# A change to a kernel

A Trainium2 kernel in Tile. Each change is traced through the code before it is run; then its result is given, and at the end why.

## The inputs

From the reference program:

~~~python
D_MODEL = 1024
BATCH = 1
SEQ = 256
DEPTH = 1
N_MEM = 256
CONV_CH = D_MODEL
CONV_WIDTH = 31
N_HEADS = 8
HEAD_DIM = D_MODEL // N_HEADS
ATTN_W = N_HEADS * HEAD_DIM
IDX_HEADS = 8
IDX_DIM = 64
TOPK_MAX = 256
Q_BLOCK = 128
X_HEADS = 4
X_HEAD_DIM = 128
X_W = X_HEADS * X_HEAD_DIM
D_FF = 4 * D_MODEL
EPS = 1e-6
IN_SIZES = (CONV_CH, CONV_CH, ATTN_W, ATTN_W, ATTN_W, IDX_HEADS * IDX_DIM, IDX_DIM, IDX_HEADS, D_MODEL, D_MODEL)
IN_WIDTH = sum(IN_SIZES)
kernel_name = "hybrid_conformer_dsa_gated_block"
_drawn_inputs = setup_inputs
def setup_inputs(seed: int = 0) -> dict:
    key = jax.random.key(seed)
    ks = jax.random.split(key, 24)
    f32 = jnp.float32
    def w(k, shape, fan_in):
        return jax.random.normal(k, shape, f32) * (fan_in ** -0.5)
    def gain(k, shape):
        return 1.0 + 0.02 * jax.random.normal(k, shape, f32)
    def bias(k, shape):
        return 0.02 * jax.random.normal(k, shape, f32)
    return {
        "x": jax.random.normal(ks[0], (BATCH, SEQ, D_MODEL), f32),
        "mem": jax.random.normal(ks[1], (BATCH, N_MEM, D_MODEL), f32),
        "norm_mix_g": gain(ks[2], (DEPTH, D_MODEL)),
        "w_in": w(ks[3], (DEPTH, D_MODEL, IN_WIDTH), D_MODEL),
        "b_gate": bias(ks[4], (DEPTH, 2 * D_MODEL)),
        "conv_w": w(ks[5], (DEPTH, CONV_WIDTH, CONV_CH), CONV_WIDTH),
        "conv_b": bias(ks[6], (DEPTH, CONV_CH)),
        "conv_ln_g": gain(ks[7], (DEPTH, CONV_CH)),
        "conv_ln_b": bias(ks[8], (DEPTH, CONV_CH)),
        "w_conv_out": w(ks[9], (DEPTH, CONV_CH, D_MODEL), CONV_CH),
        "w_attn_out": w(ks[10], (DEPTH, ATTN_W, D_MODEL), ATTN_W),
        "w_mix_out": w(ks[11], (DEPTH, D_MODEL, D_MODEL), D_MODEL),
        "norm_x_g": gain(ks[12], (DEPTH, D_MODEL)),
        "norm_mem_g": gain(ks[13], (DEPTH, D_MODEL)),
        "wx_q": w(ks[14], (DEPTH, D_MODEL, X_W), D_MODEL),
        "wx_kv": w(ks[15], (DEPTH, D_MODEL, 2 * X_W), D_MODEL),
        "wx_o": w(ks[16], (DEPTH, X_W, D_MODEL), X_W),
        "norm_ffn_g": gain(ks[17], (DEPTH, D_MODEL)),
        "w_ff1": w(ks[18], (DEPTH, D_MODEL, D_FF), D_MODEL),
        "w_ff2": w(ks[19], (DEPTH, D_FF, D_MODEL), D_FF),
        "norm_final_g": gain(ks[20], (D_MODEL,)),
    }
def setup_inputs(seed=0):
    import zlib
    import numpy as np
    out = dict(_drawn_inputs(seed))
    spreads = {}
    factors = {'norm_mix_g': 3.263,
     'b_gate': 8.0,
     'conv_b': 3.866,
     'conv_ln_g': 7.228,
     'conv_ln_b': 8.0,
     'norm_x_g': 8.0,
     'norm_mem_g': 8.0,
     'norm_ffn_g': 9.772,
     'norm_final_g': 8.86}
    for name, (base, spread) in spreads.items():
        noise = np.random.default_rng([zlib.crc32(name.encode()), seed]).standard_normal(out[name].shape)
        drawn = base * np.exp(spread * noise) if base else spread * noise
        out[name] = __import__('jax').numpy.asarray(drawn.astype(out[name].dtype))
    for name, factor in factors.items():
        out[name] = (out[name] * factor).astype(out[name].dtype)
    return out
~~~

## The kernel

This version passes the check below. Parts that the changes do not touch are left out, as marked.

~~~python
from contextlib import ExitStack
import concourse.bass as bass
import concourse.tile as tile
from concourse import mybir
from concourse.masks import make_identity
from concourse._compat import with_exitstack
F32 = mybir.dt.float32
F32R = mybir.dt.float32r
BF16 = mybir.dt.bfloat16
AF = mybir.ActivationFunctionType
ALU = mybir.AluOpType
AX = mybir.AxisListType
PSUM = bass.MemoryType.PSUM
P = 128
D = 1024
S = 256
# ... lines 17 to 22 stand in the diff
K_TOP = 64
IDX_SCALE = float((8 ** -0.5) * (64 ** -0.5))
ATT_SCALE = float(HD ** -0.5)
NEG_FILL = -1.0e38
NEG_TAKEN = -3.4e38
NEG_BIAS = -1.0e30
STREAM = (
    [("xk", i) for i in range(2)]
    + [("conv", i) for i in range(4)]
    + [("qi", i) for i in range(2)]
# ... lines 33 to 37 left out
    + [("ga", i) for i in range(4)]
    + [("ao", i) for i in range(4)]
    + [("co", i) for i in range(4)]
    + [("mix", i) for i in range(4)]
    + [("xq", i) for i in range(2)]
    + [("xv", i) for i in range(2)]
    + [("xo", i) for i in range(2)]
    + [("f1", 0), ("f1", 1)]
    + [(n, i) for i in range(14) for n, i in (("f1", i + 2), ("f2", i))]
# ... lines 47 to 57 stand in the diff
    def __getattr__(self, name):
        fn = getattr(self.engine, name)
        def call(*args, **kwargs):
            out = kwargs["out"] if "out" in kwargs else args[0]
            n = 1
            for d in out.shape[1:]:
                n *= d
            self.total += self.price(n, args, kwargs)
# ... lines 66 to 82 stand in the diff
    highs = ctx.enter_context(tc.tile_pool(name="highs", bufs=HALVES))
    lows = ctx.enter_context(tc.tile_pool(name="lows", bufs=HALVES))
    work = ctx.enter_context(tc.tile_pool(name="work", bufs=2))
    small = ctx.enter_context(tc.tile_pool(name="small", bufs=4))
    psum = ctx.enter_context(tc.tile_pool(name="psum", bufs=2, space=PSUM))
    def t8(name, dt=F32, shape=(P, KT, S)):
        return big.tile(list(shape), dt, tag="t8", bufs=12, name=name)
    def w2(name, dt=F32, shape=(P, 512)):
        return work.tile(list(shape), dt, tag="w2", bufs=8, name=name)
    def bank(tag, bufs, name):
        return psum.tile([P, 512], F32, tag=tag, bufs=bufs, name=name)
    def ps_mm(name):
        return bank("mm", 2, name)
    def ps_acc(name):
# ... lines 97 to 106 stand in the diff
        nload[0] += 1
        key = STREAM[c]
        raw = t8(f"raw{c}", F32, (P, N_CHUNK)) if c in EARLY else raws.tile([P, N_CHUNK], F32, tag="raw", name=f"raw{c}")
        n = KT * NK if key[0] == "ki" else N_CHUNK
# ... lines 111 to 121 stand in the diff
            whole[key] = raw.rearrange("p (k n) -> p k n", k=2 * KT)
            return
        parts = 1 if key[0] == "ki" else 2
        for q in range(parts):
            ns = slice(q * n // parts, (q + 1) * n // parts)
            high_jobs.append(lambda ns=ns, q=q, last=q == parts - 1: high(key, c, raw, ns, q, last))
    def high(key, c, raw, ns, q, last):
        n = ns.stop - ns.start
        hi = highs.tile([P, N_CHUNK // 2], F32R, tag="hi", name=f"hi{c}_{q}")[:, :n]
        lo = lows.tile([P, N_CHUNK // 2], F32R, tag="lo", name=f"lo{c}_{q}")[:, :n]
# ... lines 132 to 145 left out
    nsplit, nused, held = [0], [0], [1]
    def weights(kind, i, half, kt):
        key = (kind, i, half)
        while key not in prepared:
            split_high()
            split_low()
        nused[0] += 1
        return [w.rearrange("p (k n) -> p k n", k=kt) for w in prepared.pop(key)]
    chains, fill, turn, done = [], [], [0], []
    waiting = [False]
    def split_ahead():
        if not waiting[0]:
            split_low()
        split_high()
    def tick():
# ... lines 161 to 169 stand in the diff
        turn[0] = q
        q.pop(0)()
        if not q:
            fill.remove(q)
    def finish(chain):
        while chain in chains:
            tick()
    def start(gen):
        chains.append(gen)
        return gen
    def split(hi, lo, src):
        act(hi, src, AF.Copy)
        dve.tensor_tensor(out=lo, in0=src, in1=hi.bitcast(F32), op=ALU.subtract)
    def mm3(ps, ah, al, bh, bl, start, stop, skip=False):
# ... lines 184 to 231 stand in the diff
    cw = cst.tile([P, KT, TAPS], F32, name="cw")
# ... lines 233 to 242 stand in the diff
    zero = w2("zero")
    nc.vector.memset(zero, 0.0)
    zero_r = cst.tile([P, 512], F32R, name="zero_r")
    nc.vector.tensor_copy(zero_r, zero)
    ident = cst.tile([P, P], F32, name="ident")
    make_identity(nc, ident)
    half = cst.tile([P, 2], F32, name="half")
    nc.gpsimd.memset(half, -0.5)
    onesd = cst.tile([P, P], F32, name="onesd")
    nc.gpsimd.memset(onesd, 1.0 / D)
    table = cst.tile([P, 1], F32, name="table")
    nc.gpsimd.memset(table, 0.0)
    ki2 = cst.tile([P, S], F32, name="ki2")
# ... lines 256 to 262 stand in the diff
        nc.gpsimd.tensor_tensor(out=rs, in0=ms, in1=half, op=ALU.pow)
        return rs
    def row_square(src, rb, ss):
        junk = w2(f"junk_{src.name if hasattr(src, 'name') else ''}{rb}", BF16, (P, D))
        act(junk, src[:, rb, :], AF.Square, accum_out=ss[:, rb : rb + 1])
    def rsqrt(sums, name):
        ps = ps_aux(f"ps_{name}")
        for rb in range(2):
            pe.matmul(ps[:, 2 * rb : 2 * rb + 2], sums[:, rb * P : rb * P + P], onesd[:, :2], start=True, stop=True)
        ms = small.tile([P, 2], F32, tag="ms", name=f"ms_{name}")
        dve.tensor_scalar(ms, ps[:, :4].rearrange("p (r t) -> p r t", r=2)[:, :, 0], EPS, None, ALU.add)
        return power(ms, name)
    def spread(cols, name):
        ps = ps_aux(f"ps_{name}")
        for rb in range(2):
            pe.transpose(ps[:, rb * P : rb * P + P], cols[:, rb : rb + 1].to_broadcast([P, P]), ident)
        return ps[:, :S]
    def scaled_parts(hi, lo, src, gain):
        act(hi, src, AF.Copy, scale=gain)
        dve.scalar_tensor_tensor(out=lo, in0=src, scalar=gain, in1=hi.bitcast(F32), op0=ALU.mult, op1=ALU.subtract)
# ... lines 283 to 289 stand in the diff
        pe.matmul(ps[:, :S], whole[("xk", i)][:, ct * KT + kt, :], mem_t[:, kt, :], start=kt == 0, stop=kt == KT - 1)
# ... lines 291 to 298 stand in the diff
        row_square(x_rm, rb, ss)
    for rb in range(2):
        ms = small.tile([P, 1], F32, tag="ms1", name=f"ms_n{rb}")
        dve.tensor_scalar(ms, ss[:, rb : rb + 1], 1.0 / D, EPS, ALU.mult, ALU.add)
        rs = small.tile([P, 1], F32, tag="rs1", name=f"rs_n{rb}")
        nc.gpsimd.tensor_tensor(out=rs, in0=ms, in1=half[:, 0:1], op=ALU.pow)
        dve.tensor_scalar(x_rm[:, rb, :], x_rm[:, rb, :], rs[:, 0:1], None, ALU.mult)
    for ct in range(2):
        act(kx[:, ct, :], psk[ct][:, :S], AF.Copy)
# ... lines 308 to 310 left out
    for kt in range(KT):
        mem_keys(psk[0], 1, 0, kt)
    for rb in range(2):
        for kt in range(KT):
            pe.transpose(ptn[kt // 2][:, (kt % 2) * S + rb * P : (kt % 2) * S + rb * P + P],
                         x_rm[:, rb, kt * P : kt * P + P], ident)
# ... lines 317 to 325 stand in the diff
        act(kx[:, 2 + ct, :], psk[ct][:, :S], AF.Copy)
    split_high()
    pe.total = dve.total = 0.0
    rs_m = cst.tile([P, 2], F32, name="rs_m")
    mrb = cst.tile([P, S], F32, name="mrb")
    def memory():
        mem_rm = t8("mem_rm", F32, (P, 2, D))
        nc.sync.dma_start(mem_rm, mem.rearrange("(r p) d -> p r d", p=P))
        yield
        yield
        yield
        ss = small.tile([P, 2], F32, tag="ss", name="ss_m")
        for rb in range(2):
            row_square(mem_rm, rb, ss)
            yield
        dve.tensor_scalar(ss, ss, 1.0 / D, EPS, ALU.mult, ALU.add)
        nc.gpsimd.tensor_tensor(out=rs_m, in0=ss, in1=half, op=ALU.pow)
        yield
        act(mrb, spread(rs_m, "mrb"), AF.Copy)
    mem2 = []
    def memory_parts():
        mem_t = t8("mem_t2")
# ... lines 348 to 381 stand in the diff
        sg = w2(f"sg{i}", F32, (P, S))
        act(sg, psg[:, :S], AF.Sigmoid)
        tick()
        psa = conv_tile(i, 1)
# ... lines 386 to 399 stand in the diff
    tile_b(ps, wk, n2)
    for j in range(2):
        act(ki2[j * 64 : j * 64 + 64, :], ps[:64, :S], AF.Copy)
    wi_t = w2("wi_t", F32, (P, S))
    act(wi_t[64:NK, :], ps[64:NK, :S], AF.Copy, scale=IDX_SCALE)
    tick()
    wi = cst.tile([P, 2, 8], F32, name="wi")
    bias = [cst.tile([P, P * (qb + 1)], F32, name=f"bias{qb}") for qb in range(2)]
# ... lines 408 to 423 left out
    def index_scores():
        ps = ps_aux("ps_wi")
        for rb in range(2):
            pe.transpose(ps[:, rb * 8 : rb * 8 + 8], wi_t[64:NK, rb * P : rb * P + P], ident[64:NK, 64:NK])
        dve.tensor_copy(wi, ps[:, :16].rearrange("p (r h) -> p r h", r=2))
        for qb in range(2):
# ... lines 430 to 432 left out
            for g in range(4 // per):
                banks = [ps_acc(f"ps_idx{qb}{g}{j}").rearrange("p (a n) -> p a n", a=per) for j in range(2)]
                for a in range(per):
                    for j in range(2):
                        rows = slice(64 * j, 64 * j + 64)
                        pe.matmul(banks[j][:, a, :], qi_t[rows, per * g + a, qb * P : qb * P + P], ki2[rows, :nk],
                                  start=True, stop=True)
                for j in range(2):
# ... lines 441 to 443 left out
                    for a in range(per):
                        h = 2 * (per * g + a) + j
                        if h == 0:
                            dve.tensor_scalar(score, rl[:, a, :], wi[:, qb, 0:1], None, ALU.mult)
                        else:
                            dve.scalar_tensor_tensor(out=score, in0=rl[:, a, :], scalar=wi[:, qb, h : h + 1], in1=score,
                                                     op0=ALU.mult, op1=ALU.add)
            causal(score, qb, NEG_FILL)
            yield
            fill.insert(0, choose(qb, score))
    start(index_scores())
# ... lines 455 to 462 stand in the diff
            wh, wl = weights(kind, 2 * hf + q // 2, q % 2, 2)
            split_ahead()
            for rb in range(2):
# ... lines 466 to 472 stand in the diff
            if q == 3 and ready is not None:
                ready.append(True)
            tick()
    act(table, table, AF.Exp)
    v_rm = t8("v_rm", F32, (P, 2, D))
    for hf in range(2):
        form_a("v", hf, n2, v_rm, (1.0, 1.0))
# ... lines 480 to 489 stand in the diff
        for c, cs in enumerate(pairs):
            dve.tensor_tensor(out=acc[:, cs, :], in0=acc[:, cs, :], in1=mub, op=ALU.subtract)
            sq = vs if c == 0 else w2(f"sq_vr{c}", F32, (P, 2, S))
            act(sq, acc[:, cs, :], AF.Square)
            if c > 1:
                dve.tensor_tensor(out=vs, in0=vs, in1=before, op=ALU.add)
            before = sq
        waiting[0] = True
        yield
        waiting[0] = False
        dve.tensor_tensor(out=vs, in0=vs, in1=before, op=ALU.add)
        dve.tensor_tensor(out=vs[:, 0, :], in0=vs[:, 0, :], in1=vs[:, 1, :], op=ALU.add)
        yield
        rs = rsqrt(vs[:, 0, :], "vr")
        yield
        while not gates:
            yield
        act(table, table, AF.Silu)
        rsb = spread(rs, "rsb").unsqueeze(1).to_broadcast([P, 2, S])
        for c, cs in enumerate(pairs):
# ... lines 510 to 523 stand in the diff
        ps = ps_acc(f"ps_s{h}")
        pe.matmul(ps[:, 0:P], q[:, 0:P], k[:, 0:P], start=True, stop=True)
        pe.matmul(ps[:, P : 3 * P], q[:, P:S], k, start=True, stop=True)
        t = w2(f"att_t{h}", F32, (P, 3 * P))
        mx = small.tile([P, 2], F32, tag="mx", name=f"mx{h}")
        sm = small.tile([P, 2], F32, tag="sm", name=f"sm{h}")
        for qb in range(2):
            dve.tensor_tensor_reduce(out=t[:, parts[qb]], in0=ps[:, parts[qb]], in1=bias[qb], scale=1.0,
                                     scalar=-3.0e38, op0=ALU.add, op1=ALU.max, accum_out=mx[:, qb : qb + 1])
        dve.tensor_scalar(mx, mx, -ATT_SCALE, None, ALU.mult)
# ... lines 534 to 543 left out
        yield
# ... lines 545 to 547 left out
        ptr = w2(f"ptr{h}", F32, (P, 3 * P))
        act(ptr, pt[:, : 3 * P], AF.Copy)
        yield
        po = ps_aux(f"ps_o{h}")
        hs = slice(h * HD, h * HD + HD)
# ... lines 553 to 568 stand in the diff
    gates = []
    def gate_sigmoid():
        while len(headed) < NH:
            yield
        act(table, table, AF.Sigmoid)
        for c in range(4):
            cs = slice(2 * c, 2 * c + 2)
            act(ga_t[:, cs, :], ga_t[:, cs, :], AF.Sigmoid)
            if c == 1:
# ... lines 578 to 616 stand in the diff
            self.late, self.late_parts = late, []
            self.name, self.due, self.sums = name, [], w2(f"sums_{name}", F32, (P, 2, S))
        def pair(self, ct):
            src = h_t[:, ct : ct + 2, :]
            if ct == 0:
                act(self.sums, src, AF.Square)
                return
            sq = w2(f"sq_{self.name}{ct}", F32, (P, 2, S))
            act(sq, src, AF.Square)
# ... lines 626 to 630 left out
        def add(self):
# ... lines 632 to 638 left out
        def by_row(self, ps, parts, exponent=-0.5):
# ... lines 640 to 644 left out
            for rb in range(2):
                dve.tensor_scalar(ms[:, rb : rb + 1], ps[rb][:, 0:1], EPS, None, ALU.add)
            if exponent == -0.5:
                return power(ms, self.name)
            dve.reciprocal(ms, ms)
            return ms
    def residual(x2, g):
        def go(ct, ps):
# ... lines 653 to 663 stand in the diff
            if ct % 2 == 1:
                sq_x.pair(ct - 1)
            else:
                sq_x.add()
        return go
# ... lines 669 to 683 stand in the diff
        yield
        dve.tensor_scalar(sc, rs, ATT_SCALE, None, ALU.mult)
        dve.tensor_scalar(nsc, rs, -ATT_SCALE, None, ALU.mult)
        scale_x.append(True)
    scale_x, valued = [], []
    def cross_head(h):
        yield
        while not scale_x:
            yield
        ps = ps_acc(f"ps_xs{h}").rearrange("p (r n) -> p r n", r=2)
        for rb in range(2):
# ... lines 695 to 700 left out
        for rb in range(2):
# ... lines 702 to 705 left out
        for rb in range(2):
# ... lines 707 to 709 left out
        for rb in range(2):
            for kb in range(2):
                pe.transpose(pt[:, kb, rb * P : rb * P + P], p[:, rb, kb * P : kb * P + P], ident)
        ptr = w2(f"xptr{h}", F32, (P, 2, S))
        act(ptr, pt, AF.Copy)
        yield
        while not valued:
            yield
# ... lines 718 to 733 stand in the diff
        banks = [ps_acc(f"ps_{name}{c}") for c in range(4)]
        banks_of.update({ct: banks[ct // 2].rearrange("p (j n) -> p j n", j=2) for ct in range(KT)})
        return [banks[ct // 2][:, (ct % 2) * S : (ct % 2) * S + S] for ct in range(KT)]
    def form_c(kind, i, dst, x2, ks):
        for k in range(2):
            w = weights(kind, i, k, 1)
            split_ahead()
            if kind == "xo":
# ... lines 742 to 748 stand in the diff
        w = [weights(kind, i, k, 1) for k in range(2)]
        held[0] = 2
        for ct in range(0, KT, 2):
# ... lines 752 to 764 stand in the diff
    lows_of = []
    sq_f = Squares("ff")
    def xo_residual(ct):
# ... lines 768 to 780 stand in the diff
    h_rm = t8("h_rm", F32, (P, 2, D))
    g_out = t8("g_out", F32, (P, D))
    nc.sync.dma_start(g_out, gout.partition_broadcast(P))
    r2 = []
    def ff_scale():
        for ct in range(0, KT, 2):
            sq_f.pair(ct)
            yield
            sq_f.add()
        sq_f.fold(True)
        yield
        yield
        r2.append(sq_f.by_row([ps_aux(f"ps_ff{rb}")[:, :2] for rb in range(2)], [sq_f.sums[:, 0, :]], -1))
        for rb in range(2):
            for hf in range(2):
                yield
                ps = ps_aux(f"ps_hr{rb}{hf}")
                for j in range(4):
                    pe.transpose(ps[:, j * P : j * P + P], h_t[:, 4 * hf + j, rb * P : rb * P + P], ident)
                act(h_rm[:, rb, hf * 512 : hf * 512 + 512], ps, AF.Copy)
# ... lines 801 to 809 stand in the diff
    def ff1(c):
        parts = t8(f"fs{c}", F32R, (P, 4, S))
        jobs = []
        def after(ct, ps):
            jobs.append(start(activation(ps, ct, parts[:, ct % 2, :], parts[:, 2 + ct % 2, :])))
        if c == 0:
            form_b_late("f1", c, f2, after, ps_of=ps_aux)
        else:
            form_b("f1", c, f2, after)
        return parts[:, :2, :], parts[:, 2:, :], jobs
# ... lines 820 to 827 stand in the diff
    rs = small.tile([P, 2], F32, tag="rso", name="rs_o")
    def last_residual(rb, n, lo, hi):
        h = h_rm[:, rb, lo:hi]
        dve.scalar_tensor_tensor(out=h, in0=dst[rb][lo // 512][:, lo % 512 : lo % 512 + hi - lo],
                                 scalar=r2[0][:, rb : rb + 1], in1=h, op0=ALU.mult, op1=ALU.add)
        junk = w2(f"junk_o{rb}{n}")
        act(junk[:, : hi - lo], h, AF.Square, scale=1.0 / 32, accum_out=ss[:, rb, n : n + 1])
# ... lines 835 to 841 left out
    def last_norm(rb):
# ... lines 843 to 845 left out
        scale = rs[:, rb : rb + 1]
        for n, (lo, hi) in enumerate(((0, 352), (352, 704), (704, D))):
            cols = hg[:, rb, lo:hi]
# ... lines 849 to 868 left out
    ws = {(c, k): weights("f2", c, k, 1) for c in (14, 15) for k in range(2)}
    for rb in range(2):
        for n, lo, hi in ((0, 0, 512), (2, 512, D)) if rb == 0 else ((0, 0, 512), (1, 512, 768), (2, 768, D)):
# ... lines 872 to 875 left out
def _stream(np, w):
    w_in = w["w_in"]
    a, g, q, k, v, qi = (w_in[:, o : o + n] for o, n in
                         ((0, D), (D, D), (2 * D, D), (3 * D, D), (4 * D, D), (5 * D, 512)))
    gc, ga = w_in[:, 5704 : 5704 + D], w_in[:, 6728 : 6728 + D]
    def cols(m, i):
        return m[:, i * 256 : i * 256 + 256].reshape(KT, P, 2, P).transpose(2, 0, 1, 3).reshape(2 * KT, P, P)
    def quarter(m, i, nkt):
        hf, kq = divmod(i, nkt // 4)
        return m[kq * 512 : kq * 512 + 512, hf * 512 : hf * 512 + 512].reshape(4, P, 512)
    out = np.empty((len(INDEX), P, KT * S), np.float32)
    for (kind, i), n in INDEX.items():
# ... lines 888 to 905 left out
def kernel(**inputs):
# ... lines 907 to 912 left out
    def cols(v):
# ... lines 914 to 923 left out
    args = [nc.dram_tensor(f"in_{n}_dram", a.shape, mybir.dt.from_np(a.dtype), kind="ExternalInput").ap()
            for n, a in arrays.items()]
    args.append(nc.dram_tensor("out_0_dram", (2, P, D), F32, kind="ExternalOutput").ap())
# ... lines 927 to 931 left out
~~~

## The check

Each version is built for the chip and then run in the instruction-level simulator with its race detector on. The run must end, and the outputs must be finite and agree with the reference within bounds. A version can fail by a data race, a semaphore race, a deadlock, NaN or inf, wrong values, a read of memory that it has not written, or a refusal by the build. The simulator fills memory that was never written with NaN and refuses most reads of bytes that still belong to an earlier tile. Tile gives a tile its slot at its first write; tiles of one tag take their slots in the order in which the code first writes them, while other ready work may be reordered; a deadlock over slots is found when the kernel is built.

## Change 1, to the kernel above

~~~diff
--- before.py
+++ after.py
@@ -17,6 +17,7 @@
 KT = D // P
 EPS = 1e-6
 TAPS = 31
+ADDED = (13, 12)
 NH = 8
 HD = 128
 XH = 4
@@ -47,11 +48,12 @@
     + [("f2", 14), ("f2", 15)]
 )
 INDEX = {c: n for n, c in enumerate(c for c in STREAM if c[0] != "ki")}
+BY_BANK = (0, 2, 4, 6, 1, 3, 5, 7)
 NK = 72
 N_CHUNK = KT * S
 HALVES = 6
-EARLY = (3, STREAM.index(("co", 0)))
-WHOLE = (("xk", 0), ("xk", 1), ("co", 0))
+EARLY = (3,)
+WHOLE = (("xk", 0), ("xk", 1))
 class Counted:
     def __init__(self, engine, price):
         self.engine, self.price, self.total = engine, price, 0.0
@@ -66,17 +68,21 @@
             return fn(*args, **kwargs)
         return call
 def pe_price(n, args, kwargs):
-    return n / 2.4 * (1 if args[1].dtype == F32R else 4)
+    return n / 2.4 + 13 if args[1].dtype == F32R else n / 0.6
 def dve_price(n, args, kwargs):
     pointer = any(isinstance(a, bass.AP) and a.shape[-1] == 1 for a in list(args[2:]) + list(kwargs.values()))
-    return n / 0.96 + (125 if pointer else 70)
+    return n / 0.96 + (200 if pointer else 155)
+def act_price(n, args, kwargs):
+    return n / 1.4 + 200 + 95 * any(isinstance(a, bass.AP) for a in kwargs.values())
 @with_exitstack
 def block_kernel(ctx, tc, x, xt, mem, memt, wst, wki, vecs, convw, gout, out):
     nc = tc.nc
     ctx.enter_context(tc.manual_schedule())
     pe = Counted(nc.tensor, pe_price)
     dve = Counted(nc.vector, dve_price)
-    act = nc.scalar.activation
+    scalar = Counted(nc.scalar, act_price)
+    def act(*args, **kwargs):
+        return scalar.activation(*args, **kwargs)
     cst = ctx.enter_context(tc.tile_pool(name="cst", bufs=1))
     big = ctx.enter_context(tc.tile_pool(name="big", bufs=1))
     raws = ctx.enter_context(tc.tile_pool(name="raws", bufs=3))
@@ -97,10 +103,28 @@
         return bank("acc", 4, name)
     def ps_aux(name):
         return bank("aux", 2, name)
+    class Pair:
+        def __init__(self, name, kts=KT):
+            self.tiles = [t8(f"{name}{n}", F32R, (P, 4, 2, S)) for n in range(kts // 4)]
+        def hi(self, kt, n=1):
+            t = self.tiles[kt // 4][:, kt % 4 : kt % 4 + n, 0, :]
+            return t[:, 0, :] if n == 1 else t
+        def lo(self, kt, n=1):
+            t = self.tiles[kt // 4][:, kt % 4 : kt % 4 + n, 1, :]
+            return t[:, 0, :] if n == 1 else t
+        def both(self, kt):
+            return self.tiles[kt // 4][:, kt % 4, :, :].rearrange("p a n -> p (a n)")
+    class Parts:
+        def __init__(self, h, l):
+            self.h, self.l = h, l
+        def hi(self, kt):
+            return self.h[:, kt, :]
+        def lo(self, kt):
+            return self.l[:, kt, :]
     prepared, whole = {}, {}
     nload = [0]
     high_jobs, low_jobs = [], []
-    def load(parts=1, by_kt=False, before=lambda q: None):
+    def load(parts=1, before=lambda q: None):
         if nload[0] >= len(STREAM):
             return
         c = nload[0]
@@ -111,11 +135,6 @@
         src = wki if key[0] == "ki" else wst[INDEX[key]]
         for q in range(parts):
             before(q)
-            if by_kt:
-                ns = slice(q * n // parts // 2, (q + 1) * n // parts // 2)
-                nc.sync.dma_start(raw.rearrange("p (c m) -> p c m", c=2)[:, :, ns],
-                                  src.rearrange("p (c m) -> p c m", c=2)[:, :, ns])
-                continue
             ns = slice(q * n // parts, (q + 1) * n // parts)
             nc.sync.dma_start(raw[:, ns], src[:, ns])
         if key in WHOLE:
@@ -161,9 +180,16 @@
         for c in list(chains):
             if next(c, "end") == "end":
                 chains.remove(c)
-        while (len(fill) > 1 or (fill and (len(done) > 5 or nused[0] < 5))) and dve.total < pe.total - 1000:
+        nturn[0] += 1
+        while (len(fill) > 1 or (fill and (len(done) > 5 or nused[0] < 5))) and dve.total < pe.total - 700:
             fill_one()
+        for g in groups:
+            while g.ready() and scalar.total < pe.total:
+                g.product()
+            g.finish()
         dve.total = max(dve.total, pe.total - 2000)
+        scalar.total = max(scalar.total, pe.total - 2000)
+    nturn, groups = [0], []
     def fill_one():
         some = [q for q in fill[:3] if q is not turn[0]] or fill
         q = some[0] if len(some[0]) < 10 and len(fill) > 3 else max(some, key=len)
@@ -184,48 +210,45 @@
         pe.matmul(ps, ah, bh, start=start, stop=False, skip_group_check=skip)
         pe.matmul(ps, ah, bl, start=False, stop=False, skip_group_check=skip)
         pe.matmul(ps, al, bh, start=False, stop=stop, skip_group_check=skip)
-    def tile_b(ps, w, x2, kts=range(KT)):
+    def tile_b(ps, w, x2, kts=range(KT), wide=False, first=0, last=KT - 1):
         ps = ps[: w[0].shape[2]]
         for kt in kts:
-            mm3(ps[:, :S], w[0][:, kt, :], w[1][:, kt, :], x2[0][:, kt, :], x2[1][:, kt, :], kt == 0, kt == KT - 1)
-    def form_b(kind, i, x2, after):
+            if wide:
+                pe.matmul(ps, w[0][:, kt, :], x2.both(kt), start=kt == first, stop=False, skip_group_check=True)
+                pe.matmul(ps[:, :S], w[1][:, kt, :], x2.hi(kt), start=False, stop=kt == last, skip_group_check=True)
+            else:
+                mm3(ps[:, :S], w[0][:, kt, :], w[1][:, kt, :], x2.hi(kt), x2.lo(kt), kt == first, kt == last)
+    def form_b(kind, i, x2, after, wide=True):
         for ct in range(2):
             w = weights(kind, i, ct, KT)
             split_ahead()
             ps = ps_mm(f"ps_{kind}{i}{ct}")
-            tile_b(ps, w, x2)
-            after(2 * i + ct, ps[:, :S])
+            tile_b(ps, w, x2, wide=wide)
+            after(2 * i + ct, ps if wide else ps[:, :S])
             tick()
-    def form_b_late(kind, i, x2, after, cuts=(KT - 1,), ps_of=None):
+    def form_b_late(kind, i, x2, after, cuts=(KT - 1,), ps_of=None, wide=True):
         ws, banks = [], []
         held[0] = 2
         for ct in range(2):
             ws.append(weights(kind, i, ct, KT))
             split_ahead()
-            banks.append((ps_of or ps_mm)(f"ps_{kind}{i}{ct}")[:, :S])
-            tile_b(banks[ct], ws[ct], x2, range(cuts[0]))
+            banks.append((ps_of or ps_mm)(f"ps_{kind}{i}{ct}"))
+            tile_b(banks[ct], ws[ct], x2, range(cuts[0]), wide)
         for lo, hi in zip(cuts, (*cuts[1:], KT)):
             for ct in range(2):
-                tile_b(banks[ct], ws[ct], x2, range(lo, hi))
+                tile_b(banks[ct], ws[ct], x2, range(lo, hi), wide)
         for ct in range(2):
-            after(2 * i + ct, banks[ct])
+            after(2 * i + ct, banks[ct] if wide else banks[ct][:, :S])
             tick()
         held[0] = 1
-    def form_b_whole(kind, i, x, after, cuts):
-        w = whole[(kind, i)]
-        banks = [ps_acc(f"ps_{kind}{i}{ct}")[:, :S] for ct in range(2)]
-        for lo, hi in zip((0, *cuts), (*cuts, KT)):
-            for ct in range(2):
-                for kt in range(lo, hi):
-                    pe.matmul(banks[ct], w[:, ct * KT + kt, :], x[:, kt, :], start=kt == 0, stop=kt == KT - 1)
-            split_ahead()
-            if hi == KT:
-                load()
-            tick()
-        for ct in range(2):
-            after(2 * i + ct, banks[ct])
-    def copy_to(dst):
-        return lambda ct, ps: act(dst[:, ct, :], ps, AF.Copy)
+    def total(dst, ps, bias=None):
+        if bias is None:
+            act(dst, ps[:, S:], AF.Copy)
+        else:
+            act(dst, ps[:, S:], AF.Identity, bias=bias)
+        dve.tensor_tensor(out=dst, in0=ps[:, :S], in1=dst, op=ALU.add)
+    def total_to(dst):
+        return lambda ct, ps: total(dst[:, ct, :], ps)
     vec = cst.tile([P, 72], F32, name="vec")
     nc.scalar.dma_start(vec, vecs)
     bgc, bga, cvb, lng, lnb, g_mix, g_mem, g_x, g_ffn = (vec[:, 8 * j : 8 * j + 8] for j in range(9))
@@ -233,10 +256,12 @@
     mem_t = t8("mem_t")
     x_rm = t8("x_rm", F32, (P, 2, D))
     def load_rows(q):
-        for rb in range(2 * q):
-            nc.sync.dma_start(x_rm[:, rb, :], x[rb * P : (rb + 1) * P, :])
-    load(4, True, lambda q: nc.sync.dma_start(mem_t[:, 2 * q : 2 * q + 2, :], memt[:, 2 * q : 2 * q + 2, :]))
-    load(2, False, load_rows)
+        nc.sync.dma_start(x_rm[:, q, :], x[q * P : (q + 1) * P, :])
+    def load_memory(q):
+        for kt in ((0,), (2, 4), (6,), ())[q]:
+            nc.sync.dma_start(mem_t[:, kt : kt + 2, :], memt[:, kt : kt + 2, :])
+    load(4, load_memory)
+    load(2, load_rows)
     load(2)
     nc.sync.dma_start(cw, convw.rearrange("p (k t) -> p k t", k=KT))
     load()
@@ -256,7 +281,7 @@
     nc.scalar.activation(half, half, AF.Sigmoid, bias=0.0, scale=0.0)
     nc.gpsimd.memset(half, -0.5)
     ps = ps_aux("ps_warm")
-    for j in range(5):
+    for j in range(9):
         nc.tensor.matmul(ps, zero_r[:, :P], zero_r, start=True, stop=True)
     def power(ms, name):
         rs = small.tile([P, 2], F32, tag="rs", name=f"rs_{name}")
@@ -283,7 +308,7 @@
     kv = t8("kv", F32, (P, 2, XH * S))
     kx = kv[:, 0, :].rearrange("p (h n) -> p h n", h=XH)
     vx = kv[:, 1, :].rearrange("p (r n) -> p r n", r=2)
-    n2 = t8("n_h", F32R), t8("n_l", F32R)
+    n2 = Pair("n")
     ss = small.tile([P, 2], F32, tag="ss", name="ss_n")
     ptn = [ps_acc(f"pt_n{c}") for c in range(4)]
     def mem_keys(ps, i, ct, kt):
@@ -291,8 +316,8 @@
     for kt in range(KT):
         dve.tensor_scalar(mem_t[:, kt, :], mem_t[:, kt, :], g_mem[:, kt : kt + 1], None, ALU.mult)
     psk = [ps_mm(f"ps_xk0{ct}") for ct in range(2)]
-    for kt in range(KT):
-        for ct in range(2):
+    for ct in range(2):
+        for kt in range(KT):
             mem_keys(psk[ct], 0, ct, kt)
     load()
     for rb in range(2):
@@ -317,9 +342,8 @@
     for kt in range(KT):
         mem_keys(psk[1], 1, 1, kt)
     load()
-    for kt in range(KT):
-        scaled_parts(n2[0][:, kt, :], n2[1][:, kt, :], ptn[kt // 2][:, (kt % 2) * S : (kt % 2) * S + S],
-                     g_mix[:, kt : kt + 1])
+    for kt in BY_BANK:
+        scaled_parts(n2.hi(kt), n2.lo(kt), ptn[kt // 2][:, (kt % 2) * S : (kt % 2) * S + S], g_mix[:, kt : kt + 1])
     split_high()
     split_low()
     for ct in range(2):
@@ -348,34 +372,69 @@
         nc.sync.dma_start(mem_t, memt)
         yield
         yield
-        mem2.extend((t8("mem_h", F32R), t8("mem_l", F32R)))
+        mem2.append(Pair("mem"))
         for kt in range(KT):
-            scaled_parts(mem2[0][:, kt, :], mem2[1][:, kt, :], mem_t[:, kt, :], g_mem[:, kt : kt + 1])
+            scaled_parts(mem2[0].hi(kt), mem2[0].lo(kt), mem_t[:, kt, :], g_mem[:, kt : kt + 1])
             yield
     u = t8("u")
     acc = t8("acc")
-    usum = cst.tile([P, S], F32, tag="sums", bufs=2, name="usum")
+    added = t8("added")
+    prod = t8("prod", F32, (P, 2, 4, S))
+    nc.gpsimd.memset(prod[:, :, :, : TAPS - 1], 0.0)
+    nc.gpsimd.memset(acc[:, :, 0:1], 0.0)
+    usum = cst.tile([P, 2, S], F32, name="usum")
+    summed = []
+    class Group:
+        def __init__(self, g):
+            self.g, self.ts = g, range(4 * g, 4 * g + 4)
+            self.left = [(s, t) for s in range(TAPS - 1, TAPS - 1 - ADDED[g], -1) for t in range(4)]
+            self.singles = 4 * (TAPS - 1 - ADDED[g])
+            self.issued, self.open = -2, False
+        def ready(self):
+            return self.open and self.left and (self.left[0][1] or nturn[0] >= self.issued + 2)
+        def product(self):
+            s, t = self.left.pop(0)
+            j, r = TAPS - 1 - s, self.ts[t]
+            act(prod[:, self.g, t, s:], u[:, r, : S - s], AF.Copy, scale=cw[:, r, j : j + 1])
+            if t == 3:
+                nc.gpsimd.dma_start(added[:, self.ts[0] : self.ts[0] + 4, :].rearrange("p t n -> p (t n)"),
+                                    prod[:, self.g, :, :].rearrange("p t n -> p (t n)"), accum_op=ALU.add)
+                self.issued = nturn[0]
+        def finish(self, now=False):
+            if not self.open or self.left or self.singles or not (now or nturn[0] >= self.issued + 2):
+                return
+            self.open = False
+            half = [acc[:, self.ts[0] + 2 * h : self.ts[0] + 2 * h + 2, :] for h in range(2)]
+            both = acc[:, self.ts[0] : self.ts[0] + 4, :]
+            dve.tensor_tensor(out=both, in0=both, in1=added[:, self.ts[0] : self.ts[0] + 4, :], op=ALU.add)
+            pair = w2(f"usum{self.g}", F32, (P, 2, S))
+            dve.tensor_tensor(out=pair, in0=half[0], in1=half[1], op=ALU.add)
+            dve.tensor_tensor(out=usum[:, self.g, :], in0=pair[:, 0, :], in1=pair[:, 1, :], op=ALU.add)
+            summed.append(self.g)
+            if len(summed) == 2:
+                dve.tensor_tensor(out=usum[:, 0, :], in0=usum[:, 0, :], in1=usum[:, 1, :], op=ALU.add)
+                start(layer_norm())
+    groups.extend(Group(g) for g in range(2))
     def tap(t, s):
         def go():
-            j = TAPS - 1 - s
+            w = cw[:, t, TAPS - 1 - s : TAPS - s]
             if s == 0:
-                act(acc[:, t, :], u[:, t, :], AF.Identity, scale=cw[:, t, j : j + 1], bias=cvb[:, t : t + 1])
+                act(added[:, t, :], u[:, t, :], AF.Identity, scale=w, bias=cvb[:, t : t + 1])
+                return
+            if s == 1:
+                dve.tensor_scalar(acc[:, t, s:], u[:, t, : S - s], w, None, ALU.mult)
             else:
-                dve.scalar_tensor_tensor(out=acc[:, t, s:], in0=u[:, t, : S - s], scalar=cw[:, t, j : j + 1],
-                                         in1=acc[:, t, s:], op0=ALU.mult, op1=ALU.add)
-            if s == TAPS - 1:
+                dve.scalar_tensor_tensor(out=acc[:, t, s:], in0=u[:, t, : S - s], scalar=w, in1=acc[:, t, s:],
+                                         op0=ALU.mult, op1=ALU.add)
+            groups[t // 4].singles -= 1
+            if s == TAPS - 1 - ADDED[t // 4]:
                 done.append(t)
-                if len(done) == KT:
-                    start(layer_norm())
-                if len(done) > 1:
-                    nc.gpsimd.tensor_tensor(out=usum, in0=usum if len(done) > 2 else acc[:, done[0], :],
-                                            in1=acc[:, t, :], op=ALU.add)
         return go
     def conv_tile(i, half):
         w = weights("conv", i, half, KT)
         split_ahead()
         ps = ps_mm(f"ps_conv{i}{half}")
-        tile_b(ps, w, n2)
+        tile_b(ps, w, n2, BY_BANK if i == half == 0 else range(KT))
         return ps
     def conv_in(i):
         psg = conv_tile(i, 0)
@@ -386,14 +445,16 @@
         dve.tensor_tensor(out=u[:, i, :], in0=psa[:, :S], in1=sg, op=ALU.mult)
         tick()
         tap(i, 0)()
-        fill.append([tap(i, s) for s in range(1, TAPS)])
+        fill.append([tap(i, s) for s in range(1, TAPS - ADDED[i // 4])])
+        if i % 4 == 3:
+            groups[i // 4].open = True
     for i in range(4):
         conv_in(i)
         if i == 1:
             start(memory())
     qi_t = t8("qi_t", F32, (P, 4, S))
     for i in range(2):
-        form_b("qi", i, n2, copy_to(qi_t))
+        form_b("qi", i, n2, total_to(qi_t))
     wk = weights("ki", 0, 0, KT)
     split_ahead()
     ps = ps_mm("ps_ki")
@@ -455,8 +516,11 @@
     for i in range(4, 8):
         conv_in(i)
     gc_t = t8("gc_t")
+    def after_gc(ct, ps):
+        total(gc_t[:, ct, :], ps, bgc[:, ct : ct + 1])
+        act(gc_t[:, ct, :], gc_t[:, ct, :], AF.Sigmoid)
     for i in range(4):
-        form_b("gc", i, n2, lambda ct, ps: act(gc_t[:, ct, :], ps, AF.Sigmoid, bias=bgc[:, ct : ct + 1]))
+        form_b("gc", i, n2, after_gc)
     def form_a(kind, hf, x2, dst, scale, ready=None):
         accs = [ps_acc(f"ps_{kind}{hf}{rb}") for rb in range(2)]
         for q in range(4):
@@ -466,7 +530,7 @@
                 rows = slice(rb * P, rb * P + P)
                 for k in range(2):
                     kt = 2 * q + k
-                    mm3(accs[rb], x2[0][:, kt, rows], x2[1][:, kt, rows], wh[:, k, :], wl[:, k, :],
+                    mm3(accs[rb], x2.hi(kt)[:, rows], x2.lo(kt)[:, rows], wh[:, k, :], wl[:, k, :],
                         kt == 0, kt == KT - 1)
                 if q == 3:
                     act(dst[:, rb, hf * 512 : hf * 512 + 512], accs[rb], AF.Copy, scale=scale[rb])
@@ -480,10 +544,10 @@
     u2 = []
     normed = []
     def layer_norm():
-        u2.extend((t8("u_h", F32R), t8("u_l", F32R)))
+        u2.append(Pair("u2"))
         yield
         mub = ps_aux("ps_mub")[:, :S]
-        pe.matmul(mub, onesd, usum, start=True, stop=True)
+        pe.matmul(mub, onesd, usum[:, 0, :], start=True, stop=True)
         mub = mub.unsqueeze(1).to_broadcast([P, 2, S])
         vs = w2("vs", F32, (P, 2, S))
         pairs = [slice(2 * c, 2 * c + 2) for c in range(4)]
@@ -510,14 +574,15 @@
             dve.tensor_tensor(out=acc[:, cs, :], in0=acc[:, cs, :], in1=rsb, op=ALU.mult)
             for t in (2 * c, 2 * c + 1):
                 act(acc[:, t, :], acc[:, t, :], AF.Silu, scale=lng[:, t : t + 1], bias=lnb[:, t : t + 1])
-        normed.append(True)
         for c in range(4):
             yield
             parts_of(pairs[c])
+            normed.append(True)
     def parts_of(cs):
-        dve.tensor_copy(u2[0][:, cs, :], acc[:, cs, :])
-        dve.tensor_tensor(out=u2[1][:, cs, :], in0=acc[:, cs, :], in1=u2[0][:, cs, :].bitcast(F32), op=ALU.subtract)
-    o2 = t8("o_h", F32R), t8("o_l", F32R)
+        hi = u2[0].hi(cs.start, 2)
+        dve.tensor_copy(hi, acc[:, cs, :])
+        dve.tensor_tensor(out=u2[0].lo(cs.start, 2), in0=acc[:, cs, :], in1=hi.bitcast(F32), op=ALU.subtract)
+    o2 = Pair("o")
     parts = (slice(0, P), slice(P, 3 * P))
     def head(h, q, k):
         yield
@@ -553,16 +618,16 @@
         pe.matmul(po[:, 0:P], v_rm[:, 0, hs], ptr[:, 0:P], start=True, stop=True)
         pe.matmul(po[:, P:S], v_rm[:, 0, hs], ptr[:, P : 2 * P], start=True, stop=False)
         pe.matmul(po[:, P:S], v_rm[:, 1, hs], ptr[:, 2 * P : 3 * P], start=False, stop=True)
-        split(o2[0][:, h, :], o2[1][:, h, :], po[:, :S])
+        split(o2.hi(h), o2.lo(h), po[:, :S])
         headed.append(h)
     heads, headed = [], []
     def qk(name):
         return big.tile([P, 2, S], F32, tag="qk", bufs=4, name=name)
     for i in range(4):
         q, k = qk(f"q{i}"), qk(f"k{i}")
-        form_b("q", i, n2, lambda ct, ps: act(q[:, ct % 2, :], ps, AF.Copy))
+        form_b("q", i, n2, lambda ct, ps: total(q[:, ct % 2, :], ps))
         def after_k(ct, ps):
-            act(k[:, ct % 2, :], ps, AF.Copy)
+            total(k[:, ct % 2, :], ps)
             heads.append(start(head(ct, q[:, ct % 2, :], k[:, ct % 2, :])))
         form_b("k", i, n2, after_k)
     ga_t = t8("ga_t")
@@ -578,39 +643,40 @@
                 yield
         gates.append(True)
     for i in range(4):
-        form_b("ga", i, n2, lambda ct, ps: act(ga_t[:, ct, :], ps, AF.Identity, bias=bga[:, ct : ct + 1]))
+        form_b("ga", i, n2, lambda ct, ps: total(ga_t[:, ct, :], ps, bga[:, ct : ct + 1]))
     start(gate_sigmoid())
     for c in heads:
         finish(c)
     ya = t8("ya")
     for i in range(4):
-        form_b("ao", i, o2, copy_to(ya))
+        form_b("ao", i, o2, total_to(ya))
     while fill:
         fill_one()
-    while not normed:
+    for g in groups:
+        while g.open and g.left:
+            g.product()
+        g.finish(True)
+    while len(normed) < 4:
         tick()
     h_t = t8("h_t")
     nc.sync.dma_start(h_t, xt)
-    m2 = t8("mix_h", F32R), t8("mix_l", F32R)
+    m2 = Pair("mix")
     low_due = []
     def gated(ct, ps):
         dve.tensor_tensor(out=gc_t[:, ct, :], in0=ps, in1=gc_t[:, ct, :], op=ALU.mult)
         dve.tensor_tensor(out=gc_t[:, ct, :], in0=gc_t[:, ct, :], in1=ga_t[:, ct, :], op=ALU.add)
-        act(m2[0][:, ct, :], gc_t[:, ct, :], AF.Copy)
+        act(m2.hi(ct), gc_t[:, ct, :], AF.Copy)
         if low_due:
             low_due.pop()()
-        low_due.append(lambda: dve.tensor_tensor(out=m2[1][:, ct, :], in0=gc_t[:, ct, :],
-                                                 in1=m2[0][:, ct, :].bitcast(F32), op=ALU.subtract))
+        low_due.append(lambda: dve.tensor_tensor(out=m2.lo(ct), in0=gc_t[:, ct, :], in1=m2.hi(ct).bitcast(F32),
+                                                 op=ALU.subtract))
         if ct < KT - 1:
             gate_branch(ct + 1)
     def gate_branch(ct):
         dve.tensor_tensor(out=ga_t[:, ct, :], in0=ya[:, ct, :], in1=ga_t[:, ct, :], op=ALU.mult)
     gate_branch(0)
     for i in range(4):
-        if i == 0:
-            form_b_whole("co", i, acc, gated, (2, 4, 6))
-        else:
-            form_b("co", i, u2, gated)
+        form_b("co", i, u2[0], gated, False)
     low_due.pop()()
     class Squares:
         def __init__(self, name, late=KT - 2):
@@ -653,11 +719,11 @@
             if ct == 3:
                 dve.tensor_tensor(out=kx, in0=kx, in1=mrb.unsqueeze(1).to_broadcast([P, XH, S]), op=ALU.mult)
             dve.tensor_tensor(out=h_t[:, ct, :], in0=ps, in1=h_t[:, ct, :], op=ALU.add)
-            act(x2[0][:, ct, :], h_t[:, ct, :], AF.Copy, scale=g[:, ct : ct + 1])
+            act(x2.hi(ct), h_t[:, ct, :], AF.Copy, scale=g[:, ct : ct + 1])
             if low_due:
                 low_due.pop()()
             low_due.append(lambda: dve.scalar_tensor_tensor(
-                out=x2[1][:, ct, :], in0=h_t[:, ct, :], scalar=g[:, ct : ct + 1], in1=x2[0][:, ct, :].bitcast(F32),
+                out=x2.lo(ct), in0=h_t[:, ct, :], scalar=g[:, ct : ct + 1], in1=x2.hi(ct).bitcast(F32),
                 op0=ALU.mult, op1=ALU.subtract))
             if ct == KT - 1:
                 low_due.pop()()
@@ -669,15 +735,15 @@
     sq_x = Squares("cx")
     start(memory_parts())
     act(table, table, AF.Exp)
-    c2 = t8("cx_h", F32R), t8("cx_l", F32R)
+    c2 = Pair("cx")
     for i in range(4):
         if i == 0:
-            form_b_late("mix", i, m2, residual(c2, g_x), (6, 7), ps_acc)
+            form_b_late("mix", i, m2, residual(c2, g_x), (6, 7), ps_acc, False)
         else:
-            form_b("mix", i, m2, residual(c2, g_x))
+            form_b("mix", i, m2, residual(c2, g_x), False)
     sc = small.tile([P, 2], F32, tag="sc", name="sc")
     nsc = small.tile([P, 2], F32, tag="nsc", name="nsc")
-    ox2 = t8("ox_h", F32R, (P, XH, S)), t8("ox_l", F32R, (P, XH, S))
+    ox2 = Pair("ox", XH)
     qx = t8("qx", F32, (P, XH, S))
     def cross_scale():
         rs = sq_x.by_row([ps_acc(f"ps_cx{rb}")[:, :2] for rb in range(2)], [sq_x.sums[:, 0, :]])
@@ -718,16 +784,16 @@
         po = ps_aux(f"ps_xo{h}")
         for kb in range(2):
             pe.matmul(po[:, :S], vx[:, kb, h * HD : h * HD + HD], ptr[:, kb, :], start=kb == 0, stop=kb == 1)
-        split(ox2[0][:, h, :], ox2[1][:, h, :], po[:, :S])
+        split(ox2.hi(h), ox2.lo(h), po[:, :S])
     heads = []
     def after_xq(ct, ps):
-        act(qx[:, ct, :], ps, AF.Copy)
+        total(qx[:, ct, :], ps)
         heads.append(start(cross_head(ct)))
     sq_x.fold(True)
     start(cross_scale())
     for i in range(2):
         (form_b_late if i == 0 else form_b)("xq", i, c2, after_xq)
-    form_a("xv", 0, mem2, vx, (rs_m[:, 0:1], rs_m[:, 1:2]), valued)
+    form_a("xv", 0, mem2[0], vx, (rs_m[:, 0:1], rs_m[:, 1:2]), valued)
     tick()
     banks_of = {}
     def open_banks(name):
@@ -742,7 +808,7 @@
                 split_ahead()
             for ct in range(KT):
                 cs = slice(ct * P, ct * P + P)
-                mm3(dst[ct], w[0][:, 0, cs], w[1][:, 0, cs], x2[0][:, ks + k, :], x2[1][:, ks + k, :],
+                mm3(dst[ct], w[0][:, 0, cs], w[1][:, 0, cs], x2.hi(ks + k), x2.lo(ks + k),
                     i == 0 and k == 0 and ct % 2 == 0, False)
             tick()
     def form_c_last(kind, i, dst, x2, ks, after):
@@ -752,13 +818,13 @@
             for k in range(2):
                 for t in (ct, ct + 1):
                     cs = slice(t * P, t * P + P)
-                    mm3(dst[t], w[k][0][:, 0, cs], w[k][1][:, 0, cs], x2[0][:, ks + k, :], x2[1][:, ks + k, :],
+                    mm3(dst[t], w[k][0][:, 0, cs], w[k][1][:, 0, cs], x2.hi(ks + k), x2.lo(ks + k),
                         False, k == 1 and t % 2 == 1)
             after(ct)
             if ct % 4 == 2:
                 tick()
         held[0] = 1
-    f2 = t8("ff_h", F32R), t8("ff_l", F32R)
+    f2 = Pair("ff")
     dst = open_banks("xo")
     form_c("xo", 0, dst, ox2, 0)
     finish(heads[3])
@@ -768,13 +834,13 @@
         cs = slice(ct, ct + 2)
         dve.tensor_tensor(out=h_t[:, cs, :], in0=banks_of[ct], in1=h_t[:, cs, :], op=ALU.add)
         for t in (ct, ct + 1):
-            act(f2[0][:, t, :], h_t[:, t, :], AF.Copy, scale=g_ffn[:, t : t + 1])
+            act(f2.hi(t), h_t[:, t, :], AF.Copy, scale=g_ffn[:, t : t + 1])
         if lows_of:
             lows_of.pop()()
         def low():
             for t in (ct, ct + 1):
-                dve.scalar_tensor_tensor(out=f2[1][:, t, :], in0=h_t[:, t, :], scalar=g_ffn[:, t : t + 1],
-                                         in1=f2[0][:, t, :].bitcast(F32), op0=ALU.mult, op1=ALU.subtract)
+                dve.scalar_tensor_tensor(out=f2.lo(t), in0=h_t[:, t, :], scalar=g_ffn[:, t : t + 1],
+                                         in1=f2.hi(t).bitcast(F32), op0=ALU.mult, op1=ALU.subtract)
         lows_of.append(low)
     form_c_last("xo", 1, dst, ox2, 2, xo_residual)
     lows_of.pop()()
@@ -801,9 +867,8 @@
     start(ff_scale())
     def activation(ps, ct, sh, sl):
         t = w2(f"ft{ct}", F32, (P, S))
-        act(t, ps, AF.Relu)
-        yield
-        dve.tensor_tensor(out=t, in0=t, in1=t, op=ALU.mult)
+        total(t, ps)
+        dve.scalar_tensor_tensor(out=t, in0=t, scalar=0.0, in1=t, op0=ALU.max, op1=ALU.mult)
         act(sh, t, AF.Copy)
         yield
         dve.tensor_tensor(out=sl, in0=t, in1=sh.bitcast(F32), op=ALU.subtract)
@@ -820,8 +885,9 @@
     pending = [ff1(0), ff1(1)]
     dst = [[ps_acc(f"ps_ff{rb}{hf}") for hf in range(2)] for rb in range(2)]
     def ff2(c, k, w, x2, rb, hf, cs=slice(0, 512)):
+        x2 = Parts(*x2[:2])
         rows, cols = slice(rb * P, rb * P + P), slice(hf * 512 + cs.start, hf * 512 + cs.stop)
-        mm3(dst[rb][hf][:, cs], x2[0][:, k, rows], x2[1][:, k, rows], w[0][:, 0, cols], w[1][:, 0, cols],
+        mm3(dst[rb][hf][:, cs], x2.hi(k)[:, rows], x2.lo(k)[:, rows], w[0][:, 0, cols], w[1][:, 0, cols],
             c == 0 and k == 0, c == 15 and k == 1, cs.start > 0)
     hg = t8("hg", F32, (P, 2, D))
     ss = small.tile([P, 2, 3], F32, tag="sso", name="ss_o")
~~~

### Trace

1. The diff in order:
 - Constants: `ADDED`, `BY_BANK`; `("co", 0)` leaves `EARLY` and `WHOLE`.
 - Prices: `act` becomes counted.
 - `Pair`/`Parts`: hi and lo interleaved in `t8` tiles.
 - `load` loses `by_kt`.
 - `tick` runs `groups`.
 - `tile_b` gains `wide` with 512 columns; `form_b_whole` goes; `total` added.
 - Startup loads, warm matmuls, xk loop order.
 - `added`, `prod`, `usum` [P,2,S], `Group` with accumulating DMAs, new `tap`.
 - All consumers move to `hi()`/`lo()`.
 - `normed` counts to 4; `activation` uses max and mult.

2. Startup. Does `load_memory` cover `mem_t`? q=0 loads 0:2, q=1 loads 2:4 and 4:6, q=2 loads 6:8, q=3 nothing: all eight. `load_rows` loads row block 0, then 1. `whole` still views [P,16,128], and `mem_keys` indexes `ct * KT + kt`. Each psk bank has its own group from kt 0 to 7, so ct outermost is harmless. Nine warm matmuls overwrite one aux bank.

3. `Pair` geometry. A tile is 4·2·256·4 = 8192 bytes, one `t8` slot, two per Pair: as many as the old h/l pair. `hi(6, 2)` gives tile 1, indices 2:4, shape [P,2,S]. `both(kt)` is 512 contiguous elements, hi then lo. `Pair("ox", XH)` is one tile and kt stops at 3. `ff2` wraps the two slices in `Parts`; k is 0 or 1 in [P,2,S].

4. Wide product. Trip kt=0: `pe.matmul(ps, w[0], x2.both(kt), start=True)` writes 512 fp32, one bank, with Wh·Xh left and Wh·Xl right. Then Wl·Xh is added to `ps[:, :S]` with start False; the bits are set, so it adds. A middle trip adds both; kt=7 ends with stop on the left half. Does the right half's missing stop matter? The Trainium skill's PSUM page says that `last_mm` behaves as 0x0, and both matmuls pass `skip_group_check=True`. `total` copies the right half to `dst`, then adds the left: the three-term sum, with one PSUM input for VectorE. Both reads of the bank are ordered through `dst`.

5. Do callers match? Those with `total`: qi, gc, q, k, ga, ao, xq, f1, all wide. `gated` and `residual` read a plain ps and get `False` in the `wide` position; `form_b_late("mix", ..., (6, 7), ps_acc, False)` is right too. ki and conv call `tile_b` with wide False. `BY_BANK` starts at 0 and ends at 7, so start and stop fall on the outer matmuls. gc adds its bias in `total` before Sigmoid. `activation` gives max(t,0)·t, the squared relu.

6. Tap coverage. Group 0: ADDED 13, products s=30..18, singles s=1..17, s=0 into `added`. 13+17+1 = 31. Group 1: 12, s=30..19, singles 1..18: 31. `singles` starts at 68 and 72, matching four tiles' lists. The weight is index 30−s, as before.

7. Is every byte of `prod` written before the DMA reads it? The memset zeroes columns 0:30 in all 8 rows. s=30 writes 30:256, so the first DMA row is full. s=29 writes 29:256 over it, and s falls, so columns below s stay zero. `acc[:, :, 0:1]` is zeroed and s=1 writes 1:256 with `tensor_scalar`; s=2 then reads 2:256. `finish` reads written bytes throughout.

8. Accumulating DMAs. `added[:, 0:4]` is written by four s=0 activations before `groups[0].open`; 4:8 likewise for group 1. Could consecutive DMAs lose an add? The skill's DMA page demands the earlier completion semaphore between accumulates to the same bytes. Both name `added` as output through tracked tiles, so Tile's write-after-write dependency supplies that wait. The next activation into `prod` is write-after-read against the DMA. The issuer is gpsimd, where accumulation is allowed. `finish` on VectorE reads `added` after the last tracked write; the two-turn distance only affects time.

9. `usum`. pair = tiles (0,1)+(2,3), then its halves, then both groups: eight tiles, times onesd = 1/D. The mean is right.

10. Can `start(layer_norm())` run before `def layer_norm`? Group 1 opens at the end of `conv_in(7)` and needs 12 shifts, each start at least 2 turns after the previous issue: 11 gaps and the final wait make about 24 turns. gc gives 8 ticks and v 8, so the definition comes first. The name is bound.

11. Termination. After ao, `fill` drains, so singles reach 0; the explicit loop empties `left`; `finish(True)` passes for both groups. layer_norm then needs `gates`; gate_sigmoid waits for 8 heads, all finished. Four `parts_of` calls append to `normed`, ending the loop.

12. `t8` slots, 12. At ga, latest conv case: kv, n0, n1, u, acc, added, prod, gc_t, v_rm, o0, o1, ga_t = 12. mem_rm and qi_t are dead if their chains have ended; index_scores has few yields and many ticks. At ya, n and v_rm are dead: 10. u2 is first written after gates and after finish, when u, added and prod are gone: kv, acc, gc_t, ga_t, ya, u2 twice, plus h_t and mix twice = 10. A hidden `t8` inside `choose` would break the exact 12; those lines are left out and not guessed at. The `w2` users `usum{g}` are short-lived.

13. Space: `usum` takes 2048 bytes where the old tag had 2·1024. Pools are unchanged.

14. Stream. co 0 now goes through `high_jobs` and `prepared` under keys ("co",0,0/1), which `form_b` pops. The removed block's `load()` paired with a WHOLE chunk, which no longer exists. The load call in the split path is left out. `mem2[0]` is evaluated at xv, after all mix ticks, so it exists.

15. Weighing. No order, coverage or shape fault was found. The riskiest new access is the chained accumulate into `added`, closed by Tile's tracking of its output. The tightest count is 12 of 12 `t8` slots at ga, which leaves some chance of a deadlock at the build. The forecast is that the version passes.

Verdict before the run: it passes the check (chance of passing: 77 in 100).

### Result

The version passed the check.

## Why change 1 passed

A near version read memory that it had not written, or went out of bounds:

~~~text
RuntimeError: Attempt to read data for sbuf tensor u21_2517 (id: 302) accessed memory that's potentially conflicting with
  - u_255 (line 95, id: 42)
~~~

From that version to this one:

~~~diff
--- before.py
+++ after.py
@@ -575,8 +575,8 @@
             for t in (2 * c, 2 * c + 1):
                 act(acc[:, t, :], acc[:, t, :], AF.Silu, scale=lng[:, t : t + 1], bias=lnb[:, t : t + 1])
-        normed.append(True)
         for c in range(4):
             yield
             parts_of(pairs[c])
+            normed.append(True)
     def parts_of(cs):
         hi = u2[0].hi(cs.start, 2)
@@ -657,5 +657,5 @@
             g.product()
         g.finish(True)
-    while not normed:
+    while len(normed) < 4:
         tick()
     h_t = t8("h_t")
~~~

The most fragile place is the handover of `u2` to `co`. The old kernel ran `co` 0 through `form_b_whole` on `acc`, with four `tick()` calls inside it. That protected the early `normed.append(True)`, because `parts_of` could run during those ticks.

The new `form_b("co", i, u2[0], gated, False)` reads all eight `kt` of both `u2` tiles in `tile_b`, before the first `tick()` of that call. `parts_of(pairs[2])` and `parts_of(pairs[3])` are the writers of the second tile.

In this version `normed.append(True)` follows each `parts_of`, and `while len(normed) < 4:` keeps ticking until all four pairs are written. The near version appended once, before the first `yield` of that loop, and `while not normed` let `co` be emitted with writes outstanding.

Its message names a read of `u21`, the tile of `kt` 4 to 7, over bytes of `u`. The check section above gives the rule: a slot comes at the first write, so a read written earlier has no data of its own. That `u20` was already filled by ticks in `ao` is likely, not shown.

`added` is held by the tracked accumulating DMAs and by `finish` reading it only once `left` and `singles` are empty.

The trace in hindsight. The forecast was right. Step 11 comes nearest to the deciding point: it has four `parts_of` calls append and end the loop. It treats this as termination only and does not say that `co` 0 now reads `u2` with no tick first, so the main risk was closed without being named. Recounted: 13+17+1 and 12+18+1 are 31; the singles are 68 and 72; 16 ticks come before `def layer_norm` against about 24; `ga` holds 12 `t8` slots. Step 12 left `choose` open and step 14 the load in the split path; the pass settles both for the build and the simulator. Step 8 rested on Tile tracking `added` as the DMA's output; chip behaviour was not run.

To carry over. When a consumer moves from one buffer to another that a generator fills across ticks, check that the flag it waits for is set after the last write, and count the ticks before its first read.
